# A change to a kernel

A Trainium2 kernel in raw Bass. Each change is traced through the code before it is run; then its result is given, and at the end why.

## The inputs

From the reference program:

~~~python
D_MODEL = 2048
BATCH = 1
SEQ = 256
DEPTH = 1
NSA_HEADS = 8
NSA_KV_HEADS = 2
NSA_GROUP = NSA_HEADS // NSA_KV_HEADS
HEAD_DIM = 128
NSA_DIM = NSA_HEADS * HEAD_DIM
NSA_KV_DIM = NSA_KV_HEADS * HEAD_DIM
CMP_BLOCK = 32
CMP_STRIDE = 16
SEL_BLOCK = 64
SEL_TOPK = 16
WINDOW = 512
WIN_Q_BLOCK = 128
SEL_Q_BLOCK = 64
ROPE_THETA = 10000.0
FORCE_SCORE = 1e9
DN_HEADS = 8
DN_HEAD_DIM = 128
DN_DIM = DN_HEADS * DN_HEAD_DIM
DN_CHUNK = 64
CONV_K = 4
D_FF = -(-(8 * D_MODEL) // (3 * 256)) * 256
NORM_EPS = 1e-6
NEG_INF = -1e30
IN_SPLITS = (NSA_DIM, 6 * NSA_KV_DIM, 3 * NSA_HEADS, 3 * DN_DIM, DN_DIM, DN_HEADS, DN_HEADS, 2 * D_MODEL)
N_IN = sum(IN_SPLITS)
D_MIX = D_MODEL
RWKV_HEAD = 64
RWKV_WIDTH = D_MIX // 2
RWKV_HEADS = RWKV_WIDTH // RWKV_HEAD
DECAY_LORA = 64
AAA_LORA = 64
GATE_LORA = 160
GN_EPS = 64e-5
QK_NOPE = 128
QK_ROPE = 64
V_HEAD = 128
MLA_WIDTH = D_MIX - RWKV_WIDTH
MLA_HEADS = MLA_WIDTH // V_HEAD
Q_LORA = 512
KV_LORA = 512
Q_BLOCK = 128
CONV_W = 3
def setup_inputs(seed=0):
    out = dict(first_inputs(seed))
    for name, value in second_inputs(seed + 1).items():
        if name != "x":
            out[name + "_2"] = value
    return out
def setup_inputs(seed=0):
    import zlib
    import numpy as np
    out = dict(_drawn_inputs(seed))
    spreads = {}
    factors = {'norm1_w': 3.36,
     'dn_norm_w': 6.308,
     'cmp_pe_k': 8.0,
     'cmp_pe_v': 8.0,
     'norm2_w': 3.164,
     'rwkv_w2_2': 30.72,
     'rwkv_k_k_2': 13.705,
     'rwkv_gn_w_2': 10.665,
     'rwkv_gn_b_2': 29.752,
     'mla_q_norm_g_2': 8.0,
     'mla_kv_norm_g_2': 5.349,
     'ffn_conv_b_2': 18.685,
     'rwkv_k_a_2': 2.95,
     'ffn_norm_g_2': 4.994}
    for name, (base, spread) in spreads.items():
        noise = np.random.default_rng([zlib.crc32(name.encode()), seed]).standard_normal(out[name].shape)
        drawn = base * np.exp(spread * noise) if base else spread * noise
        out[name] = jnp.asarray(drawn.astype(out[name].dtype))
    for name, factor in factors.items():
        out[name] = (out[name] * factor).astype(out[name].dtype)
    return out
~~~

## The kernel

This version passes the check below. Parts that the changes do not touch are left out, as marked.

~~~python
import itertools
from contextlib import ExitStack
import numpy as np
import concourse.bass as bass
from concourse import mybir
F32 = mybir.dt.float32
F32R = mybir.dt.float32r
I32 = mybir.dt.int32
ALU = mybir.AluOpType
ACT = mybir.ActivationFunctionType
AX = mybir.AxisListType
MUL, ADD, SUB, MAX = ALU.mult, ALU.add, ALU.subtract, ALU.max
SEQ = 256
# ... lines 14 to 24 left out
LOTS = [(0, 16), (16, 32), (32, 44)]
STREAMS = 2
OUT = [[0, 1, 2, 3], [8, 9, 10, 11, 12, 13, 14, 15, 4, 5, 6, 7]]
# ... lines 28 to 34 stand in the diff
       for lev in range(3, 7) for x in "ab"]
GATES = [("tr", ("PE", 0.57), ("ACT", 0.25)), ("act", ("ACT", 0.26, "exp"), ("DVE", 1.1)), ("exp", ("ACT", 1.83)), ("sp", ("DVE", 1.6)),
         ("cs", ("PE", 0.42), ("ACT", 0.15), ("DVE", 0.1)), ("kdf", ("ACT", 0.15, "exp"))]
DELTA = [("tanh", ("ACT", 1.4, "exp")), ("silu", ("DVE", 1.8)), ("sq", ("ACT", 0.96)), ("ss", ("PE", 1.75), ("ACT", 1.05, "sqrt")),
         ("rec0", ("DVE", 3.27)), ("rec1", ("DVE", 3.27)), ("nrm", ("DVE", 2.8)), ("gb", ("PE", 0.87), ("ACT", 0.52, "exp"), ("DVE", 1.2)),
         ("ge", ("ACT", 2.35, "exp")), ("kk", ("PE", 1.75), ("DVE", 1.63)), ("lt", ("PE", 0.45), ("+POOL", 2.2), ("ACT", 0.5)),
# ... lines 41 to 76 left out
def shaped(a, *dims):
    if len(dims) == 2:
        return a.rearrange("p (a b) -> p a b", a=dims[0])
    return a.rearrange("p (a b c) -> p a b c", a=dims[0], b=dims[1])
# ... lines 81 to 84 left out
class Count:
    def __init__(self, sem, known):
        self.sem, self.known, self.n, self.at = sem, known, 0, {}
    def inc(self, *name):
        self.n += 1
        if name:
            assert name not in self.at, name
            self.at[name] = self.n
        return 1
    def after(self, *name):
        return 1 if self.known is None else self.known[name]
    def also(self, *name):
        assert name not in self.at, name
        self.at[name] = self.n
    def last(self):
        return max(self.n, 1)
# ... lines 101 to 103 left out
    def take(self, *dims):
        size = 1
        for d in dims:
            size *= d
        a = self.ap[:, self.at:self.at + size]
        self.at += size
        assert self.at <= self.n, (self.at, self.n)
        return a if len(dims) == 1 else shaped(a, *dims)
class Unit:
    def __init__(self, kind, key, name, kt, bank):
        self.kind, self.key, self.name, self.kt, self.bank = kind, key, name, kt, bank
        self.parts = []
    def first(self):
        return self.parts[0][0]
    def end(self):
        return self.parts[-1][0]
# ... lines 120 to 122 left out
        self.ends, self.starts, self.mark = {}, {}, {}
# ... lines 124 to 135 left out
    def cols(self, kind, key, name, kt, cl, k0=0):
# ... lines 137 to 144 left out
def plan(banks):
# ... lines 146 to 148 left out
    def rows(kind, key, name, kt, cl, k0=0):
# ... lines 150 to 164 left out
    def dn(g, first=0, past=4):
# ... lines 166 to 212 left out
    def ffn(f, names):
# ... lines 214 to 220 left out
        def down(n):
# ... lines 222 to 233 left out
    last = list(range(RK0 + 256, RK0 + 288)) + [-1] * 32 + list(range(CQ0 + 1024, CQ0 + 1088))
# ... lines 235 to 245 left out
    uq = [list(range(192 * h, 192 * h + 128)) for h in range(8)]
# ... lines 247 to 273 left out
    def take(self, c=None, *name):
        b = self.banks[self.n % len(self.banks)]
        self.n += 1
        before = self.freed.get(b)
        self.freed[b] = (c, name)
        return b, before
# ... lines 280 to 299 left out
def arrange(main, sides):
    engines = list(main)
    free, at, given = {e: 0.0 for e in engines}, {e: 0 for e in engines}, {}
# ... lines 303 to 327 left out
    def tail(s, n):
        stack = [(s, n)]
        while stack:
            s_, n_ = stack[-1]
# ... lines 332 to 337 left out
            own = sum(c + LAG[x.strip("+")] for x, c, *_ in sides[s_][n_][1] if x[0] != "+")
# ... lines 339 to 351 left out
    def arm(s):
        n, t, of = chain[s]
        while n < len(sides[s]) and (n, -1) not in armed[s]:
            _, parts, needs = sides[s][n]
# ... lines 356 to 366 left out
    while left:
# ... lines 368 to 371 left out
        for e in engines:
# ... lines 373 to 382 left out
            if can:
                first = min(c[0] for c in can) + 0.02
# ... lines 385 to 387 left out
        assert best is not None, [(e, main[e][at[e]]) for e in engines if at[e] < len(main[e])]
# ... lines 389 to 395 left out
        free[e] = t + cost
# ... lines 397 to 402 left out
        name, parts, _ = sides[s][n]
        number += 1
        places[e][s].append(((place, number), name))
        start, last = behind(parts, i)
# ... lines 407 to 412 left out
        k, end = whole[s]
        end = max(end, free[e])
# ... lines 415 to 419 left out
def build(nc, known=None):
# ... lines 421 to 436 left out
    with ctx:
# ... lines 438 to 448 left out
        def count(name):
            counts[name] = Count(ctx.enter_context(nc.semaphore(name)), known and known[name])
            return counts[name]
# ... lines 452 to 454 left out
        xT_ = sb("xT", 16 * SEQ)
# ... lines 456 to 464 left out
        y_at = place[0]
        yT_ = sb("yT", 16 * SEQ)
        u_at = place[0]
        NU = (room - u_at) // 64 * 64
        U_ = sb("U", NU)
        hr = sb("hr", 32 * SEQ, F32R, at=h_at)
        yur = sb("yur", 16 * SEQ + NU, F32R, at=y_at)
        def split_tiles(at, n):
            return shaped(yur[:, at - y_at:at - y_at + n * SEQ], n, SEQ)
        ps = [ctx.enter_context(nc.psum_tensor(f"ps{i}", [128, 512], F32)) for i in range(8)]
        used, hi, lo = count("s_used"), count("s_hi"), count("s_lo")
        mpe, mact, mdve, mpool = count("s_main_pe"), count("s_main_act"), count("s_main_dve"), count("s_main_pool")
# ... lines 477 to 480 left out
        lact, ldve = count("s_lora_act"), count("s_lora_dve")
# ... lines 482 to 496 left out
        xT = shaped(xT_[:, :], 16, SEQ)
        hx, hxr = [shaped(a[:, :], 16, 2, SEQ) for a in (hx_, hr)]
        hhF, hlF, hh, hl = hx[:, :, 0, :], hx[:, :, 1, :], hxr[:, :, 0, :], hxr[:, :, 1, :]
        axr = shaped(yur[:, u_at - y_at + 256:u_at - y_at + 256 + 64 * SEQ], 32, 2, SEQ)
# ... lines 501 to 511 left out
        ar = Arena(U_[:, :], NU)
        rtmp = ar.take(SEQ)
        mark1 = ar.at
        qT = ar.take(8, SEQ)
        ksT, kwT = ar.take(2, SEQ), ar.take(2, SEQ)
        vs, vw = ar.take(2, 256), ar.take(2, 256)
# ... lines 518 to 525 left out
        ar.at = at0
# ... lines 527 to 546 left out
        sg = [rtmp, ar.take(SEQ)]
        ar.at = mark1
        mixT = ar.take(16, SEQ)
# ... lines 550 to 556 stand in the diff
        ar.at = mark1 + 64 * SEQ
        tb = ar.take(4, SEQ)
        gp = ar.take(4, 258)
        cb = ar.take(4, SEQ)
        ub = ar.take(4, SEQ)
        ar.at = (ar.at + 31) // 16 * 16
        sqs, acc = ar.take(2, 512), ar.take(512)
        ar.at = mark1
# ... lines 565 to 577 left out
        for _ in range(STREAMS):
# ... lines 579 to 582 left out
            end = ar.at
# ... lines 584 to 599 left out
        y_high = [[yh_at[k // 8] + SEQ * (k % 8) for k in range(16)],
# ... lines 601 to 627 left out
        for name, first, count_, branches in (("nsa", [("nsa", len(sides["nsa"]))], 12, 3),
                                              ("mla", [("mla", 7)], 4, 1)):
# ... lines 630 to 670 left out
        for x, t, of in (("uv", 0, [("rw0", 2 * len(RECUR) + taken), ("rw1", len(RECUR))]),
# ... lines 672 to 674 left out
            halves_at.setdefault(mark[x] + {0: 0, 2: 1, 4: -1, 6: 0}[t], []).append((1, t, of))
        halved = {mark[x]: (mark[x] - 1, 0) for x in ("up0", "up1", "out1")}
        halved[mark["out0"]] = mark["uv"] + 1, 0
        halved[mark["out1"] + 1] = mark["out1"], 2
        for g in range(2, 4):
            needs[units[index[("dn", g, 0, 0)]].first()] = [("cv", 3 * (g - 2) + 3)]
# ... lines 681 to 690 stand in the diff
        for u in units:
            before[u.i] = last.get(u.bank)
            last[u.bank] = u.i
        for m, (name, _, kt, cl) in enumerate(blocks):
            if len(cl) == 128 and name not in WHOLE or name.startswith("cmp"):
                cost = [TILE33 if name in WHOLE else TILE] * kt
# ... lines 697 to 700 left out
            starts, ends = p.starts.get(m, []), p.ends.get(m, [])
            for k, c in enumerate(cost):
                first = [u for u in starts if u.parts[0][3] // 128 * kt == k or len(cost) == 1]
                of = [("lo", m)] if k == 0 and m in order and m >= AHEAD else []
                of += [("parts", halved[m][0])] if m in halved and k == halved[m][1] else []
                of += (needs.get(m, []) if k == 0 else []) + [("free", before[u.i]) for u in first if before[u.i] is not None]
                gives = [("used", m)] if k == len(cost) - 1 else []
                gives += [("end", u.i) for u in ends if k == len(cost) - 1 or len(ends) == 2 and u is ends[0] and k == kt - 1]
# ... lines 709 to 716 stand in the diff
                if sums_x(u):
                    work["DVE"].append((m - 0.75, JOIN, [("end", u.i)], [("free", u.i)]))
                    work["ACT"].append((m - 0.75, 0.0, [], []))
# ... lines 720 to 731 stand in the diff
            n = blocks[x][2] * len(blocks[x][3]) / BLK if split_too else 0.0
            hold = 0.65 * len(halves_at.get(m, []))
            of = [("used", x - RING)] if split_too and x >= RING else []
            of += [("used", split_[order[x] - HIGH])] if split_too and order[x] >= HIGH else []
            work["ACT"].append((m, HIGHS * n + 0.8 * hold, of + [k for h in halves_at.get(m, []) for k in h[2]], [("hi", x)]))
# ... lines 737 to 750 left out
        FIRSTS = {ends[0].i for ends in p.ends.values() if len(ends) == 2}
        SUMS = {index[("dn", 0, 0, 1)]: "norm1", index[("gate", 1, 0)]: "norm2", index[("lora", 0)]: "attn_g",
                index[("gate", 2, 0)]: "ffn_g"}
        def summed_in(u):
            if u.kind == "wo":
                return "norm2"
            if u.kind == "down" and u.key[1] == 2:
                return ("attn_g", "final_g")[u.key[0] - 1]
            return "ffn_g" if u.kind == "wout" and u.key[0] == 1 else ""
        def raw_of(q):
            return ws[q % STREAMS]["raw"][q // STREAMS % 2]
        def place_of(u):
            key = u.key
            if u.kind == "gate":
                return gp[:, key[1] % 4, 2:258] if key[0] == 2 else cb[:, key[1] % 4, :]
            if u.kind == "fup":
# ... lines 767 to 774 stand in the diff
                g, n, h = key
                return zr[g % 2][:, h, :] if n == 3 else raw[g % 2][:, 2 * n + h, 3:259]
            if u.kind in ("q", "kc", "vc", "ks", "kw"):
                return {"q": qT, "kc": kcT, "vc": vcT, "ks": ksT, "kw": kwT}[u.kind][:, key[0], :]
            if u.kind == "lora":
                return lraw[:, key[0], 1:257]
            if u.kind == "rw":
                return raw_of(key[0])[:, key[1], 1:257]
            if u.kind == "lat":
                return (cqT, ckvT)[key[0] // 4][:, key[0] % 4, :]
            assert u.kind in ("uq", "uk"), u.kind
            return (flat if u.kind == "uq" else kn)[:, key[0], :]
        def normed(u):
# ... lines 788 to 797 stand in the diff
            def mm(out, l, r, start, stop):
                return e.matmul(out, l, r, start=start, stop=stop)
            def tr(out, i):
                return e.transpose(out, i, ident)
            def sums(tag):
# ... lines 803 to 808 left out
                        i = mm(ps[7][:, 0:SEQ], ones, a, n == 0, n == 3)
                else:
                    for c in (0, SEQ)[:2 if tag == "attn_g" else 1]:
# ... lines 812 to 826 stand in the diff
                    return split_tiles(y_high[u.kind == "wout"][t], 1)[:, 0, :], yl[:, t, :]
                if u.kind == "wo":
                    return mixh[:, k, :], mixl[:, k, :]
                if u.kind == "down":
                    at = 16 * (u.key[1] % 2) + k
                    return ah[:, at, :], al[:, at, :]
                if u.kind == "uq":
                    return cqT[:, k, :], None
                if u.kind in ("uk", "uv"):
                    return ckvT[:, k, :], None
                return hh[:, k, :], hl[:, k, :]
            def ready(u, k):
# ... lines 839 to 846 left out
                elif u.kind == "wout" and u.key[1] == 0 and k % 2 == 0:
                    e.wait_ge(mdve.sem, mdve.after("yl", 1, OUT[u.key[0]][k]))
# ... lines 849 to 852 left out
            def main():
                e.wait_ge(s_c0, 16)
                last = {}
                for u in units:
                    prev = last.get(u.bank)
                    last[u.bank] = u
                    out = ps[u.bank]
                    for n, (m, k0, kt, off) in enumerate(u.parts):
# ... lines 861 to 864 left out
                                e.wait_ge(lo.sem, lo.after(m))
                            else:
                                e.wait_ge(s_ring[m % RING], 16 * (m // RING + 1))
# ... lines 868 to 874 stand in the diff
                        at = (m % RING) * BLK + off
                        g = (order[m] % HIGH) * BLK + off if m in order else 0
                        first, ends = n == 0, n == len(u.parts) - 1
                        if u.kind in ("vs", "vw", "uv"):
                            for i in range(2):
                                for k in range(kt):
# ... lines 881 to 889 left out
                                    wh = high[:, g + k * nc_:g + k * nc_ + 256]
# ... lines 891 to 893 left out
                        else:
                            for k in range(kt):
# ... lines 896 to 899 left out
                                start, stop = first and k == 0, ends and k == kt - 1
                                if m not in order:
                                    if u.kind in ("cmpkc", "cmpvc"):
                                        t = mm(out[0:33, 0:128], Bb[:, k0 + k, :], ring[:, w], start, stop)
                                    else:
# ... lines 905 to 915 stand in the diff
                        if off + 128 >= nc_ or u.kind in ("vs", "vw", "uv"):
                            t.then_inc(used.sem, used.inc(m))
                        else:
                            t.then_inc(mpe.sem, mpe.inc("first", u.i))
                    if u.i in SUMS:
                        sums(SUMS[u.i])
                e.wait_ge(mpool.sem, mpool.after("acc", "final_g", 14))
                e.wait_ge(mact.sem, mact.after("sq", "final_g", 15))
# ... lines 924 to 927 left out
                i.then_inc(mpe.sem, mpe.inc("sum", "final_g"))
# ... lines 929 to 931 left out
                i.then_inc(mpe.sem, mpe.inc("rows"))
# ... lines 933 to 970 left out
                def take(c, *name):
                    b, before = rota.take(c, *name)
                    if before is not None:
                        e.wait_ge(before[0].sem, before[0].after(*before[1]))
                    return b
# ... lines 976 to 1062 left out
            def nsa_first():
                take = turns(Rota([3]))
                def compress(key, w2, is_k):
                    b = take(ndve, "x", key)
                    e.wait_ge(mact.sem, mact.after("free", index[("cmp" + key,)]))
# ... lines 1068 to 1113 left out
                            e.wait_ge(mact.sem, mact.after("free", index[("vw",)]))
# ... lines 1115 to 1175 left out
                            e.wait_ge(vc_.sem, vc_.after("S", q))
# ... lines 1177 to 1203 left out
                            t.then_inc(pc.sem, pc.inc("S", q))
# ... lines 1205 to 1213 left out
            def mla_first():
# ... lines 1215 to 1225 left out
                e.wait_ge(mact.sem, mact.after("free", index[("uq", 11)]))
# ... lines 1227 to 1229 left out
                e.wait_ge(ldve.sem, ldve.after("kpe"))
                rope(kpe[:, 0:1, :], 2, 1)
                yield "rk"
            def mla(s):
                take = turns(Rota([(7, 2)[s]]))
                for n in range(s, 4, 2):
# ... lines 1236 to 1239 left out
                    if n == s:
                        e.wait_ge(adve.sem, adve.after("kpe"))
                        e.wait_ge(mact.sem, mact.after("free", index[("uk", 7)]))
# ... lines 1243 to 1259 left out
                    if n == s:
                        e.wait_ge(mact.sem, mact.after("free", index[("uv", 3)]))
# ... lines 1262 to 1273 left out
        def _(e):
            def copy(out, i, scale=1.0):
                return e.activation(out, i, ACT.Copy, scale=scale)
            def taken_in(tag, t):
                if tag == "final_g":
                    copy(flat[:, t, :], xT[:, t, :], scale=C(tag, t, t + 1)).then_inc(mact.sem, mact.inc("hh", tag, t))
                else:
                    copy(hh[:, t, :], xT[:, t, :], scale=C(tag, t, t + 1)).then_inc(mact.sem, mact.inc("hh", tag, t))
# ... lines 1282 to 1286 left out
                e.activation(sqs[:, t % 2, 0:SEQ], xT[:, t, :], ACT.Square).then_inc(mact.sem, mact.inc("sq", tag, t))
            def root(tag, before=None):
                e.wait_ge(mpe.sem, mpe.after("sum", tag))
# ... lines 1290 to 1293 left out
            def high_of_y(block_, t):
# ... lines 1295 to 1299 left out
                else:
# ... lines 1301 to 1304 left out
                    elif t == 2:
                        e.wait_ge(adve.sem, adve.after("kpe"))
                    else:
                        for s in range(STREAMS):
                            e.wait_ge(rpe[s].sem, rpe[s].after("lw", 6 + s))
# ... lines 1310 to 1316 stand in the diff
                    return
                if u.i in FIRSTS:
                    e.wait_ge(mpe.sem, mpe.after("first", u.i))
                else:
                    e.wait_ge(used.sem, used.after(u.end()))
                if u.kind in ("vs", "vw"):
                    e.wait_ge(gact.sem, gact.after("rcol"))
                    for i in range(2):
                        c = copy((vs if u.kind == "vs" else vw)[:, i, :], ps[u.bank][:, SEQ * i:SEQ * i + SEQ], scale=rcol[:, i:i + 1])
                        c.then_inc(mact.sem, mact.inc("free", u.i) if i else mact.inc())
                    return
                if u.kind == "uv":
                    a = key[0]
                    copy(vm[:, :, 256 * a:256 * a + 256], shaped(ps[u.bank][:, :], 2, SEQ)).then_inc(mact.sem, mact.inc("free", u.i))
                    return
                if u.kind in ("cmpkc", "cmpvc"):
                    if u.kind == "cmpvc":
                        e.wait_ge(npe.sem, npe.after("x", "kc"))
                    copy(hidT[0:33, :], ps[u.bank][0:33, 0:128]).then_inc(mact.sem, mact.inc("free", u.i))
                    return
                if u.kind == "gate":
                    f, t = key
                    if t >= 4:
                        e.wait_ge(mdve.sem, mdve.after("tb", f, t - 4))
# ... lines 1341 to 1346 left out
                elif u.kind == "mg":
                    t = key[0] * 16 + key[1]
                    if t >= 4:
# ... lines 1350 to 1359 stand in the diff
                        c, name = (ddve, ("zz", g - 2)) if n == 3 else (cdve, ("conv", 2, g - 2))
                        e.wait_ge(c.sem, c.after(*name))
                elif u.kind == "q" and key[0] == 7:
                    e.wait_ge(gpe.sem, gpe.after("gl"))
                elif u.kind == "lora":
                    e.wait_ge(mpool.sem, mpool.after("pads"))
                elif u.kind == "rw":
                    q, j = key
                    if q >= 2 * STREAMS:
                        e.wait_ge(rpe[q % STREAMS].sem, rpe[q % STREAMS].after("rows", q - 2 * STREAMS))
                    else:
# ... lines 1371 to 1377 stand in the diff
                    e.wait_ge(mdve.sem, mdve.after("free", u.i))
                    taken_in(summed_in(u), key[-1])
                elif u.kind == "gate" and key[0] == 1:
                    tanh_of(u)
                elif u.kind == "mg":
                    t = key[0] * 16 + key[1]
                    e.wait_ge(mpool.sem, mpool.after("sc", u.i))
                    e.activation(sg[t % 4], sg[t % 4], ACT.Tanh, scale=0.5).then_inc(mact.sem, mact.inc("sig", t))
                elif u.kind == "up" and key[0] == 1:
                    e.wait_ge(mdve.sem, mdve.after("m", key[1]))
                    copy(mixh[:, key[1], :], mixT[:, key[1], :]).then_inc(mact.sem, mact.inc("mixh", key[1]))
            def evac2(u):
                if u.kind == "gate" and u.key[0] == 2:
                    tanh_of(u)
                elif u.kind == "fup":
# ... lines 1393 to 1395 left out
                    copy(ah[:, at, :], alF[:, at, :]).then_inc(mact.sem, mact.inc("ah", f, t))
# ... lines 1397 to 1404 left out
            def split(m):
# ... lines 1406 to 1411 left out
                if k >= HIGH:
                    e.wait_ge(used.sem, used.after(split_[k - HIGH]))
                copy(high[:, g:g + n], ring[:, o:o + n]).then_inc(hi.sem, hi.inc(m))
            def main():
                e.wait_ge(s_c0, 16)
                copy(sg[1][:, 0:1], C("eps")).then_inc(mact.sem, mact.inc())
                for i, (a, n) in enumerate(FIRST):
                    e.wait_ge(s_x[i], 16)
                    for t in range(a, a + n):
                        copy(hh[:, t, :], xT[:, t, :], scale=C("norm1", t, t + 1)).then_inc(mact.sem, mact.inc("hh", "norm1", t))
# ... lines 1422 to 1455 left out
                e.wait_ge(mpe.sem, mpe.after("sum", "final_g"))
                e.activation(rcol, ps[7][:, 0:2], ACT.Sqrt, scale=1.0 / DM, bias=C("eps")).then_inc(mact.sem, mact.inc("rt", "final_g"))
            def gates():
                e.wait_ge(gpe.sem, gpe.after("gl"))
                e.wait_ge(s_cst, 16)
                copy(gl, shaped(ps[4][:, 0:256], 2, 128)[:, :, 0:40]).then_inc(gact.sem, gact.inc("gl"))
                copy(rcol, ps[4][:, 256:258]).then_inc(gact.sem, gact.inc("rcol"))
# ... lines 1463 to 1468 left out
                e.activation(sp2, sp2, ACT.Exp).then_inc(gact.sem, gact.inc("exp"))
                e.activation(ea, C("a_log"), ACT.Exp).then_inc(gact.sem, gact.inc("ea"))
                e.wait_ge(gact.sem, gact.after("exp"))
# ... lines 1472 to 1475 left out
                copy(gc16, ps[3][:, 0:16]).then_inc(gact.sem, gact.inc("gct"))
                copy(ngc.rearrange("p a b -> p (a b)"), ps[3][:, 0:16], scale=-1.0).then_inc(gact.sem, gact.inc("ngc"))
# ... lines 1478 to 1481 left out
            def deltanet():
# ... lines 1483 to 1486 left out
                for g in range(4):
# ... lines 1488 to 1518 left out
                    copy(LTm, shaped(ps[b][:, :], 4, 128)).then_inc(dact.sem, dact.inc("lt", g))
# ... lines 1520 to 1522 left out
                    copy(Vr, shaped(ps[b][:, :], 4, 128)).then_inc(dact.sem, dact.inc("vr", g))
# ... lines 1524 to 1530 left out
                    copy(vn[:, :, 0, :], shaped(ps[b][:, 0:256], 2, 128)).then_inc(dact.sem, dact.inc("vn0", g))
# ... lines 1532 to 1534 left out
                    copy(Sd, shaped(ps[b][:, 0:256], 2, 128)).then_inc(dact.sem, dact.inc("sd", g))
# ... lines 1536 to 1591 left out
            def lora():
                e.wait_ge(ldve.sem, ldve.after("head1"))
# ... lines 1594 to 1596 left out
            def trig():
                e.wait_ge(ldve.sem, ldve.after("sin"))
                e.activation(sin2, sin2, ACT.Sin).then_inc(lact.sem, lact.inc("sin"))
                yield "sin1"
                e.wait_ge(ldve.sem, ldve.after("cos"))
                e.activation(cos2, cos2, ACT.Sin).then_inc(lact.sem, lact.inc("cos"))
                yield "cos1"
            def rwkv(s):
# ... lines 1605 to 1612 left out
                for q in range(s, 8, STREAMS):
# ... lines 1614 to 1618 left out
                    else:
                        e.wait_ge(ldve.sem, ldve.after("k_a"))
# ... lines 1621 to 1627 left out
                    copy(w["g"], ps[b][:, 0:256]).then_inc(ac.sem, ac.inc("g", q))
# ... lines 1629 to 1631 left out
                    copy(KK, k, scale=C("k_k", q, q + 1)).then_inc(ac.sem, ac.inc("kk1", q))
# ... lines 1633 to 1650 left out
                    copy(Br, ps[b][:, 256:384]).then_inc(ac.sem, ac.inc("br", q))
                    copy(Kr, ps[b][:, 384:512]).then_inc(ac.sem, ac.inc("kr", q))
# ... lines 1653 to 1655 left out
                    for c in range(2):
                        b, _ = rota.take()
                        e.wait_ge(pc.sem, pc.after("G", c, q))
                        copy(G, ps[b][:, 0:128]).then_inc(ac.sem, ac.inc("G", c, q))
# ... lines 1660 to 1663 left out
                            e.wait_ge(pc.sem, pc.after("S", q))
# ... lines 1665 to 1671 left out
                        copy(yc[:, 128 * c:128 * c + 128], ps[b][:, 0:128]).then_inc(ac.sem, ac.inc("yc", c, q))
# ... lines 1673 to 1690 left out
            def mla(s):
                bank = (7, 2)[s]
                for n in range(s, 4, 2):
# ... lines 1694 to 1699 left out
                    for j in range(i + 1):
# ... lines 1701 to 1703 left out
                        copy(PTm[j], shaped(ps[bank][:, :], 4, 128)).then_inc(aact.sem, aact.inc("pt", n, j))
# ... lines 1705 to 1716 left out
        def _(e):
            def tt(out, a, b, op):
                return e.tensor_tensor(out, a, b, op)
# ... lines 1720 to 1723 left out
            def stt(out, a, s, b, op0, op1):
                return e.scalar_tensor_tensor(out=out, in0=a, scalar=s, in1=b, op0=op0, op1=op1)
            def low_of(tag, t):
                e.wait_ge(mact.sem, mact.after("hh", tag, t))
                stt(hl[:, t, :], xT[:, t, :], C(tag, t, t + 1), hh[:, t, :], MUL, SUB).then_inc(mdve.sem, mdve.inc("hl", tag, t))
# ... lines 1729 to 1735 left out
                    e.wait_ge(mdve.sem, mdve.last())
                    tt(rs, rs, ps[7][:, SEQ:2 * SEQ], MUL).then_inc(mdve.sem, mdve.inc("m2"))
            def low_of_y(block_, t):
# ... lines 1739 to 1786 stand in the diff
                if tag not in ("", "final_g") and key[-1] < 15:
                    low_of(tag, key[-1])
                elif u.kind == "gate" and key[0] == 1:
                    tb_of(u)
                elif u.kind == "gate":
# ... lines 1792 to 1797 left out
                    stt(o, g[:, 1:257], w[1], o, MUL, ADD).then_inc(mdve.sem, mdve.inc())
                    e.wait_ge(mdve.sem, mdve.last())
                    stt(o, g[:, 2:258], w[2], o, MUL, ADD).then_inc(mdve.sem, mdve.inc("conv", t))
                elif u.kind == "fup":
# ... lines 1802 to 1807 stand in the diff
                    e.wait_ge(mact.sem, mact.after("mixh", t))
                    tt(mixl[:, t, :], mixT[:, t, :], mixh[:, t, :], SUB).then_inc(mdve.sem, mdve.inc("mixl", t))
            def evac2(u):
# ... lines 1811 to 1817 left out
            def tb_of(u):
                f, t = u.key
                e.wait_ge(mact.sem, mact.after("tanh", u.i))
                stt(tb[:, t % 4, :], tb[:, t % 4, :], 1.0, cb[:, t % 4, :], ADD, MUL).then_inc(mdve.sem, mdve.inc("tb", f, t))
# ... lines 1822 to 1828 left out
            def main():
# ... lines 1830 to 1858 left out
                e.wait_ge(mact.sem, mact.after("rt", "final_g"))
                e.reciprocal(rcol, rcol).then_inc(mdve.sem, mdve.inc("rcol"))
                e.wait_ge(mpe.sem, mpe.after("rows"))
                for k in range(0, 16, 2):
                    e.wait_ge(mact.sem, mact.after("hh", "final_g", 15))
                    tt(flat[:, k:k + 2, :], flat[:, k:k + 2, :], rep(ps[7][:, SEQ:2 * SEQ], 2), MUL).then_inc(mdve.sem, mdve.inc("o", k))
            def gates():
# ... lines 1866 to 1884 left out
                stt(gdec, sp1, -1.0, rep(ea, 2), MUL, MUL).then_inc(gdve.sem, gdve.inc("gdec"))
# ... lines 1886 to 1961 left out
            def deltanet():
                rota = Rota([5, 6, 7])
                for g in range(4):
# ... lines 1965 to 1968 left out
                    stt(cv, tm, 1.0, cv, ADD, MUL).then_inc(ddve.sem, ddve.inc("silu", g))
# ... lines 1970 to 2055 left out
                        e.wait_ge(mact.sem, mact.after("free", index[("cmpkc",)]))
# ... lines 2057 to 2140 left out
            def scaled():
# ... lines 2142 to 2173 left out
            def lora():
# ... lines 2175 to 2177 left out
                for j in range(3):
                    e.wait_ge(ldve.sem, ldve.n - 2)
                    stt(lh[:, j, :], lh[:, j, :], C("mu", 24 + j, 25 + j), lraw[:, j, 1:257], MUL, ADD)\
                        .then_inc(ldve.sem, ldve.inc())
                e.wait_ge(ldve.sem, ldve.last())
                ts1(lh[:, 3, :], lh[:, 0, :], C("head", 1, 2), MUL).then_inc(ldve.sem, ldve.inc("head1"))
                for name in ("w0", "a0", "k_a"):
                    ts1(C(name), C(name), 0.5, MUL).then_inc(ldve.sem, ldve.inc("k_a") if name == "k_a" else ldve.inc())
                for a in (0, 64):
                    e.tensor_copy(kpe[a:a + 64, 0, :], lraw[64:128, 2, 1:257]).then_inc(ldve.sem, ldve.inc("kpe") if a else ldve.inc())
                yield "lora1"
                e.wait_ge(lact.sem, lact.after("g"))
                ts(lh[:, 1:3, :], lh[:, 1:3, :], 0.5, 0.5, MUL, ADD).then_inc(ldve.sem, ldve.inc())
                ts1(lh[:, 0, :], lh[:, 0, :], C("head", 0, 1), MUL).then_inc(ldve.sem, ldve.inc("lora"))
                yield "lora2"
            def rwkv(s):
# ... lines 2194 to 2201 left out
                for q in range(s, 8, STREAMS):
# ... lines 2203 to 2221 left out
                    stt(A, A, 1.0, KK, ADD, MUL).then_inc(vc_.sem, vc_.inc())
# ... lines 2223 to 2227 left out
                    stt(LD, E, -1.0, LD, ADD, SUB).then_inc(vc_.sem, vc_.inc())
# ... lines 2229 to 2240 left out
                    stt(Bt, A, 0.5, LD, MUL, MUL).then_inc(vc_.sem, vc_.inc())
# ... lines 2242 to 2253 left out
                    for c in range(2):
# ... lines 2255 to 2257 left out
                        if c == 0:
                            b, _ = rota.take()
                            e.wait_ge(pc.sem, pc.after("S", q))
                            stt(S, ps[b][:, 0:128], em[:, 3:4], bones, MUL, MUL).then_inc(vc_.sem, vc_.inc("S", q))
# ... lines 2262 to 2271 left out
            def mla_first():
# ... lines 2273 to 2281 left out
                for c, src, gain in ((0, cqT, "qn"), (1, ckvT, "kvn")):
# ... lines 2283 to 2285 left out
                    tt(yT[:, 4:8, :], src, src, MUL).then_inc(adve.sem, adve.inc("sq", c))
# ... lines 2287 to 2303 left out
            def mla(s):
                scale = 192 ** -0.5
                bank = (7, 2)[s]
                for n in range(s, 4, 2):
# ... lines 2308 to 2312 left out
                    if n == 1:
                        e.wait_ge(used.sem, used.after(units[index[("uv", 3)]].end()))
# ... lines 2315 to 2333 left out
            weave(main(), [Side(n, places["DVE"][n], g) for n, g in (
                ("gates", gates()), ("cv", convs()), ("dn", deltanet()), ("nsa", nsa_first()), ("nsa0", nsa(0)), ("nsa1", nsa(1)),
                ("lora", lora()), ("trig", trig()), ("xs", scaled()), ("rw0", rwkv(0)), ("rw1", rwkv(1)), ("mla", mla_first()), ("mla0", mla(0)), ("mla1", mla(1)))])
        @block.gpsimd
        def _(e):
            def tt(out, a, b, op):
                return e.tensor_tensor(out, a, b, op)
# ... lines 2341 to 2347 stand in the diff
                    tt(d, d, rs, MUL).then_inc(mpool.sem, mpool.inc("sc", u.i))
                elif tag and 1 <= u.key[-1] < 15:
                    t = u.key[-1]
# ... lines 2351 to 2356 left out
            def main():
# ... lines 2358 to 2366 left out
                for m in range(M + 1):
# ... lines 2368 to 2378 left out
                    if m == mark["main2"]:
                        e.wait_ge(used.sem, used.after(m - 1))
                        e.memset(lraw[:, :, 0:1], 0.0).then_inc(mpool.sem, mpool.inc("pads"))
                    if m == mark["ffn2"]:
                        e.wait_ge(used.sem, used.after(m - 1))
# ... lines 2384 to 2446 left out
        def _(e):
            def load(m):
# ... lines 2449 to 2452 left out
                if m >= RING:
                    e.wait_ge(used.sem, used.after(m - RING))
# ... lines 2455 to 2463 left out
            for m in range(4, M):
                if m == mark["main2"] + RING - 1:
                    e.wait_ge(used.sem, used.after(mark["main2"] - 1))
# ... lines 2467 to 2485 left out
    I, J = i[:, None], i[None, :]
# ... lines 2487 to 2517 left out
    for name, key in (("norm1", "norm1_w"), ("norm2", "norm2_w"), ("normf", "norm_f_w"), ("attn_g", "attn_norm_g_2"),
                      ("ffn_g", "ffn_norm_g_2"), ("final_g", "final_norm_g_2"), ("w0", "rwkv_w0_2"),
                      ("a0", "rwkv_a0_2"), ("k_k", "rwkv_k_k_2"), ("k_a", "rwkv_k_a_2"), ("r_k", "rwkv_r_k_2"),
                      ("gn_w", "rwkv_gn_w_2"), ("gn_b", "rwkv_gn_b_2"), ("qn", "mla_q_norm_g_2"),
                      ("kvn", "mla_kv_norm_g_2"), ("conv2b", "ffn_conv_b_2"), ("dn_norm", "dn_norm_w"),
                      ("conv", "conv_w"), ("conv2", "ffn_conv_w_2")):
# ... lines 2524 to 2534 left out
def kernel(**inputs):
# ... lines 2536 to 2543 left out
    for name, k0, kt, cl in specs:
        src = inp[name].reshape(-1, inp[name].shape[-1])[128 * k0:128 * (k0 + kt)]
        n = len(cl)
        dst = w[at:at + 128 * kt * n].reshape(128, kt, n)
# ... lines 2548 to 2568 left out
~~~

## The check

Each version is built for the chip and then run in the instruction-level simulator with its race detector on. The run must end, and the outputs must be finite and agree with the reference within bounds. A version can fail by a data race, a semaphore race, a deadlock, NaN or inf, wrong values, a read of memory that it has not written, or a refusal by the build. The simulator fills memory that was never written with NaN and refuses most reads of bytes that still belong to an earlier tile. The race detector takes semaphore waits and drains, with what follows from them, as order. Queue order serves between TensorE's matmuls and transposes, except in the row-tile case below; on another engine it does not order a compute instruction's write after an earlier compute instruction's read, whatever the distance. It also counts as data races, when nothing orders them, two engines on one PSUM bank and 32-partition quadrant, reads included; two matmuls from different row tiles of one tiling mode into one bank and quadrant; and two Pool instructions in which different Q7 cores both read or both write the same 16 partitions, the cores being counted from each operand's start partition. A wait on an engine's compute instruction covers its earlier compute instructions. Most reads of SBUF or PSUM bytes last written under another tensor's name are refused, padding included.

## Change 1, to the kernel above

~~~diff
--- before.py
+++ after.py
@@ -28,7 +28,7 @@
 FIRST = [(0, 2), (2, 2), (4, 4), (8, 4), (12, 4)]
 LAG = {"PE": 0.23, "DVE": 0.12, "ACT": 0.14, "POOL": 0.12}
 LOAD = 1.28
-TILE, TILE4, TILE33, ROWS = 0.346, 0.432, 0.23, 0.70
+TILE, TILE4, TILE33, ROWS = 0.341, 0.432, 0.23, 0.70
 HIGHS, LOWS, COPY, JOIN, SCALE = 0.96, 1.145, 0.3, 0.34, 0.8
 INVERSE = [("blk", ("DVE", 2.17), ("PE", 0.25)), ("inv0", ("DVE", 4.4))] \
     + [(f"inv{lev}{x}", ("PE", 0.6 if (lev, x) == (6, "b") else 0.85), ("DVE", 0.34 if x == "a" or lev == 6 else 1.02 if lev == 5 else 1.09))
@@ -550,7 +550,6 @@
         mixh_at = u_at + ar.at
         ar.take(16 * SEQ)
         sg += [ar.take(SEQ), ar.take(SEQ)]
-        um = ar.take(2, SEQ)
         assert ar.at <= dn0
         mixl, mixh, yl = split_tiles(u_at + mark1, 16), split_tiles(mixh_at, 16), split_tiles(y_at, 16)
         yh_at = [mixh_at, u_at + dn0]
@@ -681,10 +680,12 @@
             needs[units[index[("dn", g, 3, 0)]].first()] = [("dn", (g - 2) * len(names) + names.index("z") + 1)]
         for q in range(2 * STREAMS, 8):
             needs[units[index[("rw", q, 0)]].first()] = [(f"rw{q % STREAMS}", (q // STREAMS - 2) * len(RECUR) + taken)]
-        def one_half(u):
-            return u.kind in ("cmpkc", "cmpvc", "vs", "vw", "uv", "uq", "uk")
         def sums_x(u):
             return u.kind in ("wo", "down", "wout")
+        def by_vector(u):
+            return sums_x(u) or u.kind == "up"
+        def scaled_later(u):
+            return not by_vector(u) and u.kind not in ("cmpkc", "cmpvc", "vs", "vw", "uv", "uq", "uk")
         work = {"PE": [], "ACT": [], "DVE": [], "POOL": []}
         last = {}
         before = {}
@@ -709,8 +710,9 @@
                 work["PE"].append((m + k / len(cost), c, of, gives))
         for m in range(M + 3):
             ends = p.ends.get(m - 1, [])
-            own = [u for u in ends if not sums_x(u)]
-            both_ = [u for u in ends if not one_half(u)]
+            own = [u for u in ends if not by_vector(u)]
+            then = [u for u in ends if by_vector(u)]
+            scaled = [u for u in ends if scaled_later(u)]
             later = [u.kind for u in p.ends.get(m - 2, [])]
             mixed = later.count("mg") > 0
             for u in ends[:-1]:
@@ -720,12 +722,12 @@
                 else:
                     work["ACT"].append((m - 0.75, COPY, [("end", u.i)], [("free", u.i), ("data", u.i)]))
                     work["DVE"].append((m - 0.75, 0.0, [], []))
-            own, then = [u for u in own if u in ends[-1:]], [u for u in both_ if u in ends[-1:]]
+            own, then = [u for u in own if u in ends[-1:]], [u for u in then if u in ends[-1:]]
             work["ACT"].append((m - 0.5, COPY * (len(own) + later.count("mg") + later.count("up")), [("end", u.i) for u in own] + [("data", u.i) for u in p.ends.get(m - 2, []) if u.kind == "mg"],
-                                [("free" if one_half(u) else "half", u.i) for u in own] + [("data", u.i) for u in own if one_half(u)], "exp" if mixed else None))
-            work["DVE"].append((m - 0.5, sum(JOIN if u.kind == "wout" else 2 * JOIN + 0.1 if sums_x(u) or u.kind == "up" else JOIN for u in then) + JOIN * later.count("up"),
-                                [("end" if sums_x(u) else "half", u.i) for u in then], [("free", u.i) for u in then]))
-            work["POOL"].append((m - 0.5, SCALE * len(both_), [("free", u.i) for u in both_], [("data", u.i) for u in both_]))
+                                [("free", u.i) for u in own] + [("data", u.i) for u in own if not scaled_later(u)], "exp" if mixed else None))
+            work["DVE"].append((m - 0.5, JOIN * (len(then) + later.count("up")),
+                                [("end", u.i) for u in then], [("free", u.i) for u in then]))
+            work["POOL"].append((m - 0.5, SCALE * len(scaled), [("free", u.i) for u in scaled], [("data", u.i) for u in scaled]))
             work["POOL"].append((m, 0.0, [("used", m - 1)] if 0 < m <= M else [], []))
             x = m + AHEAD
             split_too = x < M and x in order
@@ -767,8 +769,6 @@
                 return ub[:, key[1] % 4, :]
             if u.kind == "mg":
                 return sg[(key[0] * 16 + key[1]) % 4]
-            if u.kind == "up":
-                return um[:, key[1] % 2, :]
             if u.kind == "gates":
                 return qT[:, 7, :]
             if u.kind == "dn":
@@ -788,10 +788,6 @@
             return u.kind in ("gates", "dn", "q", "kc", "vc", "ks", "kw", "mg", "gate", "fup", "lora", "rw", "lat")
         rs_read = {"norm2": index[("mg", 1, 15)], "attn_g": index[("fup", 1, 43)], "ffn_g": index[("rw", 7, 2)],
                    "final_g": index[("fup", 2, 43)]}
-        def both(a, b):
-            a, b = min(a, b) - y_at, max(a, b) - y_at
-            x = min(a, b - a - SEQ)
-            return yur[:, a - x:2 * b - a - x].rearrange("p (t n) -> p t n", t=2)[:, :, x:x + SEQ]
         block = ctx.enter_context(nc.Block())
         @block.tensor
         def _(e):
@@ -812,15 +808,6 @@
                         mm(ps[7][:, c:c + SEQ], ones, acc[:, c:c + SEQ], True, False)
                         i = mm(ps[7][:, c:c + SEQ], ones, last[:, c:c + SEQ], False, True)
                 i.then_inc(mpe.sem, mpe.inc("sum", tag))
-            def halves(u, k):
-                if u.kind in ("up", "wout"):
-                    t = 8 * u.key[0] + k if u.kind == "up" else OUT[u.key[0]][k]
-                    return both(y_high[u.kind == "wout"][t], y_at + SEQ * t)
-                if u.kind == "wo":
-                    return both(mixh_at + SEQ * k, u_at + mark1 + SEQ * k)
-                if u.kind == "down":
-                    return axr[:, 16 * (u.key[1] % 2) + k, :, :]
-                return hxr[:, k, :, :]
             def moving(u, k):
                 if u.kind in ("up", "wout"):
                     t = 8 * u.key[0] + k if u.kind == "up" else OUT[u.key[0]][k]
@@ -868,7 +855,7 @@
                         else:
                             yield m + off / nc_
                         if n == 0 and prev is not None:
-                            c = mact if one_half(prev) else mdve
+                            c = mdve if by_vector(prev) else mact
                             e.wait_ge(c.sem, c.after("free", prev.i))
                         if n == 0 and u.kind in ("cmpkc", "cmpvc"):
                             e.wait_ge(ndve.sem, ndve.after("B", u.kind[3:]))
@@ -905,11 +892,8 @@
                                         t = mm(out[:, 0:SEQ], ring[:, w], moving(u, k0 + k)[0], start, stop)
                                     continue
                                 wh = high[:, g + k * nc_:g + k * nc_ + 128]
-                                if u.kind == "wout":
-                                    for n_, half in enumerate(moving(u, k0 + k)):
-                                        mm(out[:, 0:SEQ], wh, half, start and n_ == 0, False)
-                                else:
-                                    mm(shaped(out[:, :], 2, SEQ), wh, halves(u, k0 + k), start, False)
+                                for n_, half in enumerate(moving(u, k0 + k)):
+                                    mm(out[:, 0:SEQ], wh, half, start and n_ == 0, False)
                                 for j in (k, k - 1) if k % 2 else ():
                                     w = slice(at + j * nc_, at + j * nc_ + 128)
                                     t = mm(out[:, 0:SEQ], ringl[:, w], moving(u, k0 + j)[0], False, stop and j == k - 1)
@@ -1310,7 +1294,7 @@
                 copy(split_tiles(y_high[block_][t], 2), yT[:, t:t + 2, :]).then_inc(mact.sem, mact.inc("yh", block_, t))
             def evac0(u):
                 src, key = ps[u.bank][:, 0:SEQ], u.key
-                if u.kind in ("down", "wout", "wo"):
+                if by_vector(u):
                     if summed_in(u) and (u.kind == "wout" or key[-1] == 15):
                         e.wait_ge(mdve.sem, mdve.after("free", u.i))
                         taken_in(summed_in(u), key[-1])
@@ -1350,10 +1334,6 @@
                         e.wait_ge(mdve.sem, mdve.after("sg", t - 4))
                     elif t == 2:
                         e.wait_ge(nact.sem, nact.after("o", 3))
-                elif u.kind == "up":
-                    t = key[0] * 16 + key[1]
-                    if t >= 2:
-                        e.wait_ge(mdve.sem, mdve.after("sg", t - 2))
                 elif u.kind == "dn":
                     g, n, h = key
                     if g >= 2:
@@ -1371,7 +1351,7 @@
                         e.wait_ge(mpool.sem, mpool.after("pads2"))
                 elif u.kind == "lat" and key[0] in (0, 4):
                     e.wait_ge(ldve.sem, ldve.after("pos" if key[0] == 0 else "cos"))
-                copy(place_of(u), src).then_inc(mact.sem, mact.inc("free" if one_half(u) else "half", u.i))
+                copy(place_of(u), src).then_inc(mact.sem, mact.inc("free", u.i))
             def evac1(u):
                 key = u.key
                 if summed_in(u) and u.kind != "wout" and key[-1] < 15:
@@ -1739,48 +1719,37 @@
                 e.wait_ge(mact.sem, mact.after("yh", block_, t))
                 tt(yl[:, t:t + 2, :], yT[:, t:t + 2, :], split_tiles(y_high[block_][t], 2), SUB)\
                     .then_inc(mdve.sem, mdve.inc("yl", block_, t))
-            def rest(u, dst):
-                e.wait_ge(mact.sem, mact.after("half", u.i))
-                tt(dst, dst, ps[u.bank][:, SEQ:2 * SEQ], ADD).then_inc(mdve.sem, mdve.inc("free", u.i))
             def evac0(u):
-                key = u.key
-                if one_half(u):
+                if not by_vector(u):
                     return
+                key, src = u.key, ps[u.bank][:, 0:SEQ]
+                if u.i in FIRSTS:
+                    e.wait_ge(mpe.sem, mpe.after("first", u.i))
+                else:
+                    e.wait_ge(used.sem, used.after(u.end()))
                 if u.kind == "up":
                     part, t = key
                     s = sg[t % 4]
-                    rest(u, um[:, t % 2, :])
                     e.wait_ge(mact.sem, mact.after("sig", 16 * part + t))
-                    e.wait_ge(mdve.sem, mdve.last())
                     if part == 0:
-                        stt(mixT[:, t, :], s, 1.0, um[:, t % 2, :], ADD, MUL).then_inc(mdve.sem, mdve.inc("sg", t))
+                        stt(mixT[:, t, :], s, 1.0, src, ADD, MUL).then_inc(mdve.sem, mdve.inc("free", u.i))
+                        mdve.also("sg", t)
                     else:
-                        stt(s, s, 1.0, um[:, t % 2, :], ADD, MUL).then_inc(mdve.sem, mdve.inc())
+                        stt(s, s, 1.0, src, ADD, MUL).then_inc(mdve.sem, mdve.inc("free", u.i))
                         e.wait_ge(mdve.sem, mdve.last())
                         tt(mixT[:, t, :], mixT[:, t, :], s, ADD).then_inc(mdve.sem, mdve.inc("m", t))
                         mdve.also("sg", 16 + t)
-                elif u.kind in ("wo", "down", "wout"):
-                    x = xT[:, key[-1], :]
-                    if u.i in FIRSTS:
-                        e.wait_ge(mpe.sem, mpe.after("first", u.i))
-                    else:
-                        e.wait_ge(used.sem, used.after(u.end()))
-                    if u.kind == "wout" and key[0] == 0:
-                        e.wait_ge(ldve.sem, ldve.after("xs", key[1]))
-                    parts = 1 if u.kind == "wout" else 2
-                    for j in range(parts):
-                        src = ps[u.bank][:, SEQ * j:SEQ * j + SEQ]
-                        if u.kind == "wo":
-                            i = stt(x, src, 0.5, x, MUL, ADD)
-                        else:
-                            i = tt(x, x, src, ADD)
-                        i.then_inc(mdve.sem, mdve.inc("free", u.i) if j == parts - 1 else mdve.inc())
-                        if j < parts - 1:
-                            e.wait_ge(mdve.sem, mdve.last())
-                    if summed_in(u) not in ("", "final_g") and key[-1] == 15:
-                        low_of(summed_in(u), 15)
+                    return
+                x = xT[:, key[-1], :]
+                if u.kind == "wout" and key[0] == 0:
+                    e.wait_ge(ldve.sem, ldve.after("xs", key[1]))
+                if u.kind == "wo":
+                    i = stt(x, src, 0.5, x, MUL, ADD)
                 else:
-                    rest(u, place_of(u))
+                    i = tt(x, x, src, ADD)
+                i.then_inc(mdve.sem, mdve.inc("free", u.i))
+                if summed_in(u) not in ("", "final_g") and key[-1] == 15:
+                    low_of(summed_in(u), 15)
             def evac1(u):
                 key = u.key
                 tag = summed_in(u)
@@ -1802,6 +1771,7 @@
                     f, t = key
                     at = t % 32 if t < 32 else t - 32
                     e.wait_ge(mpool.sem, mpool.after("sc", u.i))
+                    e.wait_ge(mdve.sem, mdve.after("tb", f, t))
                     stt(alF[:, at, :], tb[:, t % 4, :], 0.5, ub[:, t % 4, :], MUL, MUL).then_inc(mdve.sem, mdve.inc("v", f, t))
                 elif u.kind == "up" and key[0] == 1:
                     t = key[1]
@@ -2341,7 +2311,7 @@
             def evac0(u):
                 tag = summed_in(u)
                 if normed(u):
-                    e.wait_ge(mdve.sem, mdve.after("free", u.i))
+                    e.wait_ge(mact.sem, mact.after("free", u.i))
                     if u.i in NORMS:
                         e.wait_ge(mdve.sem, mdve.after("rs", NORMS[u.i]))
                     d = place_of(u)
~~~

### Trace

1. Hunks in order.
- `TILE` 0.346 to 0.341: an estimate read by the schedule builder.
- `um = ar.take(2, SEQ)` is removed from the arena `U_`.
- `one_half` is replaced by `by_vector` (wo, down, wout, up) and `scaled_later`. The work lists for ACT, DVE and POOL follow, and the "half" key disappears.
- `place_of` loses "up"; `both` and `halves` are removed.
- PE: the bank-free wait becomes `mdve if by_vector(prev) else mact`. Two 256-column matmuls into `out[:, 0:SEQ]` replace one 512-column matmul.
- ACT: `evac0` skips "up" and always increments "free".
- DVE: `rest` is removed; "up" reads PSUM directly; wo and down take one add; "fup" gains a wait on "tb".
- Pool: it waits on `mact` "free" instead of `mdve` "free".

2. Matmul arithmetic. Before, except for wout, high weights times the high and the low half filled columns 0:256 and 256:512, one half each, and the evacuation added the two. Now `for n_, half in enumerate(moving(u, k0 + k)): mm(out[:, 0:SEQ], wh, half, start and n_ == 0, False)` adds both into columns 0:256.
- k=0 of the first part: high has start=True, low has start=False and accumulates onto bits just set.
- k=1: both have start=False. Then `for j in (k, k - 1)` adds low weights times high for j=1 and j=0.
- Last k: stop falls on j=k-1, as before.

The Trainium skill's page on PSUM says a matmul without first_mm adds where the bit is set, so the sum is the same three products. All matmuls are on one queue, and PSUM writes land in issue order.

3. Are the operands of `moving` the bytes `halves` gave?
- up, t=8*part+k: `y_high[False][t]` and `yl[:, t, :]`, with `yl` at `y_at`; the old pair was `y_high[...][t]` and `y_at + SEQ*t`.
- wo: `mixh[:, k]` at `mixh_at + SEQ*k`, `mixl[:, k]` at `u_at + mark1 + SEQ*k`; identical.
- down: index `16*(key[1]%2)+k` in `ah`/`al`, the index used on `axr`. Their definitions are left out.
- The rest: `hh`, `hl` from `hxr`, printed.

Could uq/uk, whose second item is None, reach this loop? They take the branch `if m not in order`. The old `halves` would have given them hidden-state tiles, so the passing code cannot have sent them there. Both halves were read before, so the waits in `ready` must already have covered low.

4. Bank release. For a "q" unit, ACT now does `copy(place_of(u), src).then_inc(... "free")` after its wait on `used` or "first", and nothing else reads the bank. PE waits `mact` "free". For "up", DVE's first `stt` reads src and increments "free", and PE waits `mdve`. The later `tt` in part 1 does not read PSUM. Columns 256:512 have no reader left in these kinds. No bank has two engines at once: each unit has exactly one evacuating engine, because ACT returns under `by_vector` and DVE under its negation.

5. "up", first trip, part 0, t=0. DVE waits `used` (or "first") and "sig" 0, then runs `stt(mixT[:, 0], sg[0], 1.0, src, ADD, MUL)`: one SBUF and one PSUM tensor input, legal on VectorE. The old order was the same with `um` in place of src. `also("sg", 0)` names that same count. At t=4 the mg copy on ACT waits "sg" 0, so `sg[0]` is overwritten only after its reader.

Part 1, t=15: `stt(s, s, 1.0, src)` increments "free", a wait on `mdve.last()` follows, then `tt` on mixT increments "m", and `also("sg", 31)` takes that count. That closes the read-after-write on s.

6. The dropped `mdve.last()` before the mixT write had covered all earlier DVE work. mixT starts at mark1, over qT (8 tiles), ksT, kwT, vs and vw: 8+2+2+2+2 = 16 tiles. Does an unordered DVE access to those remain? Their roped values are made on DVE, read by PE, and turned into y. PE's up matmuls consume y tiles, whose `yl` come from DVE, and `used` follows those matmuls. The printed code shows this chain only in outline; no printed DVE reader escapes it.

7. Pool: `e.wait_ge(mact.sem, mact.after("free", u.i))`, then `tt(d, d, rs, MUL)`. The kinds in `normed` are exactly the ones with `scaled_later` true, and ACT writes d in that instruction. rs is guarded by `NORMS`, whose construction is left out. A rewrite of d passes through ACT, which waits on the readers of the old slot ("tb" t-4 and the like).

8. The old Pool wait also carried every earlier DVE instruction. What relied on it?
- "fup": tb written by `tb_of`, read by the `stt` with no other wait. The new `mdve.after("tb", f, t)` covers it. Could that wait be ahead of its increment on DVE? The same `stt` used tb's final value in the passing code, so `tb_of` comes first in DVE order.
- `tanh_of` writes tb slot t%4 on ACT for f=1 after "sc". The earlier reader is "v" (f, t-4) on DVE. ACT's own `copy(ah[:, at], alF[:, at])` in `evac2` of fup t-4 reads what "v" wrote, so it must follow "v"; it comes two blocks after that fup, before gate t's tanh. The wait line is left out, but the read-after-write demands it.
- f=2: `o` is presumably cb; its earlier reader is the `tb` of t-4. ACT's gate copy waits "tb" t-4, then Pool, then DVE, so the order still holds. tanh for f=2 runs in `evac2`, after "conv" on DVE.

9. Space: `um` was the last item before `assert ar.at <= dn0`, and `ar.at` is reset to `mark1 + 64 * SEQ` afterwards. No address moves, and the two `sg` tiles stay put.

10. Deadlock and stale names. The schedule no longer gives "half", nor "data" for by_vector units. The printed consumers of "data" are mg units, which POOL still gives. A first-of-two "up" would be modelled on ACT, but that list only orders work and still gives "free". Side streams shown wait `mact` "free" for cmpkc, vw, uq, uk and uv, all still incremented by ACT. Left-out lines naming `one_half`, "half" or an old `mdve` "free" cannot be checked. ACT now waits on less, and DVE's waits point to ACT and PE work that does not wait on that unit's own evacuation. No cycle appears.

11. Weighing. No printed fault was found. The riskiest access is DVE's read of tb in "fup" after Pool's wait moved to ACT; `e.wait_ge(mdve.sem, mdve.after("tb", f, t))` closes it. The remaining risk is an ordering once carried through DVE's "free", a data race, in lines left out. The forecast is a pass.

Verdict before the run: it passes the check (chance of passing: 77 in 100).

### Result

The version passed the check. It also gave the right result on a Trainium2 chip.

## Why change 1 passed

A near version failed with a data race:

~~~text
RaceCondition: Single-core race (core 0)
READ(U_57) without proper synchronization with prior op WRITE(U_57) which is DVE instruction #851, but this READ is only synchronized with DVE instructions through #850.
Prior Instruction I-31187 : DVE TensorScalarPtr wait:S[s_main_act]>=204 out=[dt.float32@U_57_set+16640:[[22912, 128], [1, 256]]] in=[dt.float32@U_57_set+16640:[[22912, 128], [1, 256]], 1, dt.float32@U_57_set+18696:[[22912, 128], [1, 256]]] op0=AluOpType.add reverse0=False op1=AluOpType.mult reverse1=False apply_transpose=False is_tensor_scalar_addr=False is_scalar_tensor_tensor=True is_tensor_tensor_scan=False negate_second_output=False  update:S[s_main_dve]++1
[cut]
~~~

From that version to this one:

~~~diff
--- before.py
+++ after.py
@@ -1772,4 +1772,5 @@
                     at = t % 32 if t < 32 else t - 32
                     e.wait_ge(mpool.sem, mpool.after("sc", u.i))
+                    e.wait_ge(mdve.sem, mdve.after("tb", f, t))
                     stt(alF[:, at, :], tb[:, t % 4, :], 0.5, ub[:, t % 4, :], MUL, MUL).then_inc(mdve.sem, mdve.inc("v", f, t))
                 elif u.kind == "up" and key[0] == 1:
~~~

The delicate place is the DVE instruction `stt(alF[:, at, :], tb[:, t % 4, :], 0.5, ub[:, t % 4, :], MUL, MUL)`. It reads a tb tile that an earlier DVE instruction in `tb_of` wrote. In the passing kernel DVE's removed `rest` incremented `mdve` "free" for the fup unit, Pool waited on that count before "sc", and the `stt` waited on "sc". By the check's rule that a wait on an engine's compute instruction covers its earlier compute instructions, this carried the tb write. The change gives "free" to ACT and Pool waits on `mact`, so "sc" no longer carries it.

The near version lacks only `e.wait_ge(mdve.sem, mdve.after("tb", f, t))`. Its message names a DVE write in `U_57` with add then mult, the shape of `tb_of`, as DVE #851, with the read covered only through #850. The cut message does not name the reader; the one line that differs, a wait on "tb" directly before this `stt`, removes the race and so points to it. The rule that queue order is not enough here comes from the message. The Trainium skill's Vector engine page agrees that the DVE drain does not make a same-engine read-after-write safe. The other reuses keep waits: mg on "sg", PE on `mdve if by_vector(prev) else mact`.

The trace in hindsight. The forecast was right. Step 8 decided it: it saw that the Pool wait had carried DVE's earlier writes and closed the tb read with the added line, which the near version's race confirms. Recounted: mixT's 16 tiles in step 6 and "sg" 31 in step 5 hold. Step 3's uq/uk branch and step 10's stale names rested on inference; step 8's "`o` is presumably cb" and the `ah` copy placed "two blocks after that fup" rested on left-out lines. The pass settles those doubts for this program in the simulator, and the chip gave the right result.

To carry over. When a cross-engine wait moves from one engine's semaphore to another's, list which earlier writes of the old engine it covered, including those read later by that same engine. Each such read that no other wait or drain still orders needs a wait or an explicit drain.
